# A change to a kernel

A Trainium2 kernel in raw Bass. Each change is traced through the code before it is run; then its result is given, and at the end why.

## The inputs

From the reference program:

~~~python
D_MODEL = 2048
BATCH = 1
SEQ = 512
DEPTH = 1
DEC_BATCH = 8
DEC_SEQ = 4
PAST_LEN = 256
PAGE_SIZE = 128
N_META = 16
HEAD_DIM = 128
GDN_HEADS = 8
FOX_HEADS = 8
GDN_WIDTH = GDN_HEADS * HEAD_DIM
FOX_WIDTH = FOX_HEADS * HEAD_DIM
MIX_WIDTH = GDN_WIDTH + FOX_WIDTH
CONV_W = 4
GDN_CONV_DIM = 3 * GDN_WIDTH
GDN_CHUNK = 64
FOX_BLOCK = 128
PEER_HEADS = 8
PEER_KEYS = 128
PEER_EXPERTS = PEER_KEYS * PEER_KEYS
PEER_DKEY = 256
PEER_HALF = PEER_DKEY // 2
PEER_TOPK = 16
PEER_BLOCK = 128
EPS = 1e-6
IN_SIZES = (GDN_CONV_DIM, GDN_HEADS, GDN_HEADS, GDN_WIDTH, 3 * FOX_WIDTH, FOX_HEADS, FOX_WIDTH)
IN_COLS = GDN_CONV_DIM + 2 * GDN_HEADS + GDN_WIDTH + 3 * FOX_WIDTH + FOX_HEADS + FOX_WIDTH
kernel_name = 'hybrid_gdn_fox_peer_step'
~~~

The reference program's inputs, by name, type and shape:

~~~text
x_prompt: float32 [1, 512, 2048]
x_sample: float32 [8, 4, 2048]
cache_k: float32 [1, 20, 128, 8, 128]
cache_v: float32 [1, 20, 128, 8, 128]
cache_logf: float32 [1, 20, 128, 8]
state_gdn: float32 [1, 8, 8, 128, 128]
state_conv: float32 [1, 8, 3, 3072]
page_table: int32 [8, 2]
meta_tokens: float32 [16, 2048]
norm_mix: float32 [1, 2048]
w_in: float32 [1, 2048, 8216]
conv_w: float32 [1, 4, 3072]
gdn_a_log: float32 [1, 8]
gdn_dt_bias: float32 [1, 8]
gdn_onorm: float32 [1, 128]
fox_f_bias: float32 [1, 8]
fox_qnorm: float32 [1, 128]
fox_knorm: float32 [1, 128]
fox_onorm: float32 [1, 128]
w_out: float32 [1, 2048, 2048]
norm_ffn: float32 [1, 2048]
peer_w_query: float32 [1, 2048, 2048]
peer_sub_keys: float32 [1, 2, 128, 128]
peer_u: float32 [1, 16384, 2048]
peer_v: float32 [1, 16384, 2048]
~~~

## The kernel

This version passes the check below. Parts that the changes do not touch are left out, as marked.

~~~python
from contextlib import ExitStack
import numpy as np
import concourse.bass as bass
from concourse import mybir
ALU = mybir.AluOpType
ACT = mybir.ActivationFunctionType
AX_X = mybir.AxisListType.X
F32 = mybir.dt.float32
I32 = mybir.dt.int32
U32 = mybir.dt.uint32
P = 128
D = 2048
KT = D // P
HEADS = 8
HD = 128
NB, NQ = 8, 4
NS = NB * NQ
# ... lines 18 to 20 left out
NPK = T0 + NP
# ... lines 22 to 24 left out
PAGES = 16
EPS = 1e-6
TOPK = 16
# ... lines 28 to 46 left out
        self.samples = base == 0
        self.seq = base - NS
        self.own = slice(slot, slot + self.n)
# ... lines 50 to 70 left out
    upto, after = [(row <= col) & same0, row <= col], [(row > col) & same0, row > col]
# ... lines 72 to 97 left out
    at, places = 0, {}
# ... lines 99 to 104 left out
        self.engine, self.sem, self.h, self.per, self.n = engine, sem, h, per, 0
# ... lines 106 to 128 left out
def build(nc, ins, outs):
    with ExitStack() as ctx:
# ... lines 131 to 139 left out
        scr = {
            "c": nc.dram_tensor("c_scratch", (2, HEADS, NPK), F32, kind="Internal").ap(),
            "xi": nc.dram_tensor("xi_scratch", (NPK, D), F32, kind="Internal").ap(),
            "w": nc.dram_tensor("w_scratch", (8 * HEADS, P, KT, HD), F32, kind="Internal").ap(),
# ... lines 144 to 149 stand in the diff
            mem[name] = stack.enter_context(nc.sbuf_tensor(name, shape, dt))
        mem["lead"] = Lead(nc, ctx)
# ... lines 152 to 161 left out
        with ExitStack() as first:
            keep(first, "const_first", [P, width - lasting])
            keep(first, "logf_past", [P, PAGES, HEADS])
# ... lines 165 to 188 left out
    sem = {n: ctx.enter_context(nc.semaphore(f"{tag}_{n}")) for n in names.split() if n not in POOL_DMA}
# ... lines 190 to 205 left out
    for n, shape in psums.items():
# ... lines 207 to 223 left out
def norm_and_gates(nc, ins, outs, mem, scr, group, stream, quota):
    cst, xnT = mem["cst"], mem["xnT"]
    T, own, samples = group.n, group.own, group.samples
    ctx, sem, buf = phase(
        nc, mem["gathering"], f"norm_{group.tag}",
        "const_in first_in vec_rows_in narrow_in bias_in pages_in x_in0 x_in1 x_squared x_root x_scaled x_turned "
        "x_evac vec_turned vecs_ready narrow_done narrow_copied gate_order act_order logf_ready c_done c_ready "
        "stored c_stored rows_ready past_in g_ready zeroed logf0_ready",
        {
# ... lines 233 to 247 left out
    with ctx:
# ... lines 249 to 255 left out
        def _(sp):
            if samples:
# ... lines 258 to 266 left out
                ):
                    sp.dma_start(buf["vec_rows"][r:r + src.shape[0], :], src).then_inc(sem["vec_rows_in"], 16)
            for i in range(T):
# ... lines 270 to 273 left out
                if i == 1:
                    sp.dma_start(buf["w_narrow"][:, :, 0:16], w_in[:, :, C_A:C_Z]).then_inc(sem["narrow_in"], 16)
                    sp.dma_start(buf["w_narrow"][:, :, 16:24], w_in[:, :, C_F:C_OG]).then_inc(sem["narrow_in"], 16)
                    for j, n in enumerate(("gdn_dt_bias", "fox_f_bias", "gdn_a_log")):
                        sp.dma_start(bias[:, j, :], ins[n][0].partition_broadcast(P)).then_inc(sem["bias_in"], 16)
# ... lines 279 to 301 left out
        def _(pool):
            if samples:
# ... lines 304 to 308 left out
                pool.wait_ge(sem["past_in"], 16 * PAGES)
            share.gather(pool)
        @block.scalar
        def _(act):
# ... lines 313 to 330 left out
            nc.scalar.activation(beta_all[:, own], narrow[:, :, 8:16], ACT.Tanh, scale=0.5).then_inc(sem["act_order"], 1)
# ... lines 332 to 335 left out
        def _(dve):
# ... lines 337 to 384 left out
            nc.vector.tensor_scalar(beta_all[:, own], beta_all[:, own], 0.5, 0.5, ALU.mult, ALU.add).then_inc(sem["g_ready"], 1)
# ... lines 386 to 430 left out
                    nc.tensor.matmul(out, logf_all[:, j, :], cst("ones"), start=False, stop=False)
                if s > 0:
                    last = nc.tensor.matmul(out, logf0[:], cst("ones"), start=False, stop=True)
# ... lines 434 to 449 left out
def segment_mark(j, step):
    return 12.5 * (j - 3) + 12.5 * step / KT
# ... lines 452 to 455 left out
def heads(nc, ins, outs, mem, scr, group, stream, quota):
    cst, xnT, vecs, mixT = mem["cst"], mem["xnT"], mem["vecs"], mem["mixT"]
    T, N, TW, samples = group.n, group.cols, group.wide, group.samples
    SR = NB * (NQ + CONV - 1) if samples else 0
# ... lines 460 to 462 left out
    NTOT = (NB if samples else 0) + T
    KS = 2 * P + NS
    keys = KA if samples else KW
# ... lines 466 to 472 stand in the diff
        nc, mem["gathering"], f"heads_{group.tag}",
        " ".join(f"w_in{s}" for s in range(W)) + " projected evacuated "
# ... lines 475 to 481 left out
        "rows_ready gs_out gp_out cs_out cp_out kept passed "
        "f_done f_cleared f_order f_squared f_sums_q f_sums_k f_root_q f_root_k f_inverted f_k_normed "
# ... lines 484 to 490 stand in the diff
            **({"w": ([P, W - 2, KT, HD],)} if W > 2 else {}),
            "raw": ([P, 3, RAW],), "th_root": ([P, max(3 * N, 2 * TW)],),
# ... lines 493 to 498 left out
            **({"hist": ([NB * 3, 3, HD],), "state": ([P, NB, HD],), "sout": ([P, NB, HD],), "apart": ([P, 2, NB, NS],),
                "um": ([P, HD],), "ub": ([P, NB, HD],)} if samples else {}),
            "f_qkvT": ([P, 2, 3, TW],), "f_th": ([P, N],), "gz2": ([P, N],),
            "f_root": ([P, 2, TW],), "f_kN": ([P, T, HD],), "f_vN": ([P, T, HD],),
            "cq": ([2, N],), "ck": ([2, keys],), "gains": ([P, 1],),
# ... lines 504 to 510 stand in the diff
        },
        {**{f"pj{i}": [P, BANK] for i in range(PJ)}, "R1": [P, 2 * BANK], "R2": [P, BANK],
         "F1": [P, BANK], "F2": [P, BANK if samples else 2 * BANK]},
    )
    yX, th_root, f_root = buf["yX"], buf["th_root"], buf["f_root"]
    buf.update(th=th_root[:, 0:3 * N].rearrange("p (s c) -> p s c", s=3),
               root=th_root[:, 0:2 * TW].rearrange("p (s c) -> p s c", s=2), sq=buf["qke"], A=buf["EN"], oN=buf["gU"],
               y=yX[:, :, 0:N], X=yX[:, 0, :].rearrange("p (t c) -> p t c", t=T),
               XT=yX[:, 1, :].rearrange("p (t c) -> p t c", t=T), QT=yX[:, 2, :].rearrange("p (t c) -> p t c", t=T),
               f_sqo=f_root[:, 0, :].rearrange("p (t c) -> p t c", t=T), f_sq=f_root)
    buf.update(sqo=buf["QT"])
    B = type("Buffers", (), buf)
    pj, R1, R2, F = [buf[f"pj{i}"] for i in range(PJ)], B.R1, B.R2, (B.F2, B.F1) if samples else (B.F1, B.F2)
# ... lines 524 to 526 left out
    gap = P - group.rows[0]
    whole = N // P
# ... lines 529 to 535 stand in the diff
        return tile[:].rearrange("p t c -> p (t c)")
    def tiles(region):
        return region[:, 0:TW].rearrange("p (t c) -> p t c", t=T)
    def cols(tile_cols, width=P):
        return tile_cols[:].unsqueeze(2).to_broadcast([P, T, width])
# ... lines 541 to 543 left out
    def sample_raw(s):
        return B.raw[:, s, 0:SR].rearrange("p (b j) -> p b j", b=NB)
# ... lines 546 to 554 left out
    def state_out(h, t):
        if samples and t == T - 1:
            return mem["S_kept"][:, h, :]
# ... lines 558 to 563 stand in the diff
            parts = [(0, VM, own[:, NS:NS + VM])] + ([(VM, end, own[:, P:P + end - VM])] if t else [])
        else:
            parts = [(0, KA, B.kT_kept[:]), (KA, min(end, BANK), own[:, 0:min(end, BANK) - KA])]
            if end > BANK:
                parts.append((BANK, end, own[:, BANK - KA:end - KA]))
# ... lines 569 to 578 left out
    with ctx:
        block = ctx.enter_context(nc.Block(no_gpsimd_drain=mem["gathering"]))
        @block.sync
        def _(sp):
            def weights():
# ... lines 584 to 594 left out
                for s in range(2):
# ... lines 596 to 598 left out
                    lead.load(sp, s, lead.rows[:, s, :].rearrange("p (k c) -> p k c", c=GW),
                              ins["w_out"][0].rearrange("(k p) c -> p k c", p=P)[:, half, 0:GW] if samples
                              else scr["w_out"][0][:, half, :])
# ... lines 602 to 605 left out
                sp.dma_start(B.state[:], ins["state_gdn"][0, :, h].rearrange("b k v -> k b v")).then_inc(sem["state_in"], 16)
            def cached():
# ... lines 608 to 618 stand in the diff
                for h in range(HEADS):
                    at, n = 100.0 * h, h + 1
# ... lines 621 to 641 left out
            def fox():
                yield -90.0
                sp.wait_ge(sem["f_cleared"], 5)
                for h in range(HEADS):
# ... lines 646 to 648 left out
                    sp.dma_start(B.cq[0:1, :], scr["c"][0, h:h + 1, group.base:group.base + N]).then_inc(sem["c_rows"], 16)
                    sp.dma_start(B.ck[1:2, :], scr["c"][1, h:h + 1, NS:NS + keys]).then_inc(sem["c_rows"], 16)
                    if samples:
                        yield at + 6
                        sp.wait_ge(sem["f_k_normed"], n)
                        for a, b, place in key_parts(h, T - 1):
                            sp.dma_start(scr["kT"][h, :, a:b], place).then_inc(sem["k_kept"], 16)
                        yield at + 9
                        sp.wait_ge(sem["f_v_copied"], n)
# ... lines 658 to 663 stand in the diff
                            a, b = blocks[j]
                            sp.dma_start(B.v_kept[0:b - a, j, :], scr["v"][h, a:b, :]).then_inc(sem["kept_in"], 16)
                        yield at + 9
                        for out, rows, own in ((kp, B.f_kN, "k"), (vp, B.f_vN, "v")):
                            sp.wait_ge(sem[f"f_{own}_copied"], n)
                            end = group.seq + whole * P
                            sp.dma_start(out[group.seq:end, h, :].rearrange("(t p) d -> p t d", p=P), rows[:, 0:whole, :]
                                         ).then_inc(sem[f"{own}_kept"], 16)
                            sp.dma_start(out[end:KW, h, :], rows[0:KW - end, whole, :]).then_inc(sem[f"{own}_kept"], 16)
# ... lines 673 to 682 left out
        def _(pe):
            ident, ones = cst("ident"), cst("ones")
# ... lines 685 to 698 left out
            def gdn():
                for h in range(HEADS):
# ... lines 701 to 711 left out
                        nc.tensor.matmul(R2[:, t * P:(t + 1) * P], tcst("after", t), B.gU[:, t, :], start=True, stop=False)
# ... lines 713 to 717 left out
                    nc.tensor.matmul(R1[:, 0:TW], ones, wide(B.gU), start=True, stop=True).then_inc(sem["upto_done"], 1)
# ... lines 719 to 721 left out
                        nc.tensor.matmul(R2[:, t * P:(t + 1) * P], B.gU[:, t, :], tcst("after", t), start=True, stop=False)
# ... lines 723 to 727 left out
                        nc.tensor.matmul(R1[:, t:t + 1], tcst("after", t), B.gcol[:, t:t + 1], start=True, stop=True)
                    nc.tensor.matmul(R1[:, 8:8 + NTOT], ones, B.gsel[:], start=True, stop=True).then_inc(sem["tails_done"], 1)
# ... lines 730 to 737 left out
                    nc.tensor.matmul(R2[:, 0:TW], ones, B.sq[:, 0, :], start=True, stop=True).then_inc(sem["squares_done"], 1)
# ... lines 739 to 741 left out
                    nc.tensor.matmul(R1[:, 0:TW], ones, B.sq[:, 1, :], start=True, stop=True).then_inc(sem["sums_done"], 1)
# ... lines 743 to 789 left out
                    for t in range(T):
                        c, step = slice(t * P, (t + 1) * P), at + 77 + ROUND * t
# ... lines 792 to 812 left out
                        if samples and t == 0:
# ... lines 814 to 820 left out
                            nc.tensor.matmul(R2[:, c], ones[0:1, :], zeros, start=False, stop=True).then_inc(sem["o_done"], 1)
# ... lines 822 to 838 left out
                    for t, (a, b) in enumerate(group.tiles):
                        last = nc.tensor.transpose(R2[:, a:b], B.oN[0:b - a, t, :], ident[0:b - a, 0:b - a])
# ... lines 841 to 862 stand in the diff
                later = past[:, :, 1:2].to_broadcast([P, NB, NQ])
                for page in (1, 0):
                    out = B.F1[:, page * NS:(page + 1) * NS].rearrange("p (b q) -> p b q", b=NB)
                    nc.tensor.matmul(out, cst("after", P, 2 * P), past[:, :, page:page + 1].to_broadcast([P, NB, NQ]),
# ... lines 867 to 892 stand in the diff
                nc.tensor.matmul(sums, B.f_vN[0:NS, 0, :], B.sPT[0:NS, 2 * NS:], start=True, stop=False)
                for b in range(NB):
                    for page in range(2):
                        last = nc.tensor.matmul(sums[:, NQ * b:NQ * (b + 1)], B.vc[:, 2 * b + page, :],
# ... lines 897 to 903 stand in the diff
                for h in range(HEADS):
                    at, n, qkv = fox_mark(h), h + 1, B.f_qkvT[:, h % 2]
# ... lines 906 to 908 left out
                    for region, i, name in ((B.F1, 0, "f_sums_q"), (B.F2, 1, "f_sums_k")):
                        nc.tensor.matmul(region[:, 0:TW], ones, B.f_sq[:, i, :], start=True, stop=True).then_inc(sem[name], 1)
# ... lines 911 to 913 left out
                    for t in range(T):
                        last = nc.tensor.transpose(B.F2[:, t * P:(t + 1) * P], qkv[:, 2, t * P:(t + 1) * P], ident)
                    if samples:
                        last = nc.tensor.transpose(B.F2[0:VM, 3 * P:3 * P + HD], qkv[:, 2, NS:NS + VM], ident)
                    last.then_inc(sem["f_v_turned"], 1)
                    yield at + 7
                    pe.wait_ge(sem["f_root_q"], n)
                    pe.wait_ge(sem["f_k_normed"], n)
# ... lines 922 to 927 stand in the diff
                        t, R, r = i - 1, F[i % 2], group.rows[i - 1]
                        q = slice(t * P, t * P + r)
                        a0, b0 = group.tiles[t]
                        if i == 1:
                            pe.wait_ge(sem["c_rows"], n * 32)
                            pe.wait_ge(sem["f_q_normed"], n)
                            if not samples:
                                pe.wait_ge(sem["f_k_copied"], n)
                                pe.wait_ge(sem["f_v_copied"], n)
# ... lines 937 to 955 left out
                    for i in range(1, T + 1):
                        t, R, r, step = i - 1, F[i % 2], group.rows[i - 1], at + START + EACH * (i - 1)
# ... lines 958 to 964 left out
                        out, own = R[0:r, 0:HD], blocks_of(t)
# ... lines 966 to 979 left out
        def _(act):
            def evacuations():
                for j in range(SEGMENTS):
# ... lines 983 to 1008 left out
                    if samples:
                        act.dma_start(scr["w"][j], slot(j)).then_inc(sem[f"w_packed{j % W}"], 16)
            def gdn():
                for h in range(HEADS):
# ... lines 1013 to 1057 left out
                    nc.scalar.copy(wide(B.XT), R1[:, 0:TW]).then_inc(sem["XT_ready"], 1)
# ... lines 1059 to 1071 left out
            def stored(own, h):
# ... lines 1073 to 1075 left out
                if h > 0 and (own == "v" or not samples):
                    act.wait_ge(sem[f"{own}_kept"], 32 * h)
            def fox():
                for h in range(HEADS):
                    at, n, qkv = fox_mark(h), h + 1, B.f_qkvT[:, h % 2]
# ... lines 1081 to 1083 left out
                    nc.scalar.activation(B.f_sq[:], qkv[:, 0:2, :], ACT.Square).then_inc(sem["f_squared"], 1)
# ... lines 1085 to 1095 left out
                    if samples:
                        nc.scalar.copy(B.vM[:], B.F2[0:VM, 3 * P:3 * P + HD])
                    nc.scalar.copy(wide(B.f_vN), B.F2[:, 0:TW]).then_inc(sem["f_v_copied"], 1)
                    yield at + 8
                    act.wait_ge(sem["f_k_turned"], n)
# ... lines 1101 to 1116 stand in the diff
                        t, R, r, step = i - 1, F[i % 2], group.rows[i - 1], at + START + EACH * (i - 1)
                        own = blocks_of(t)
                        yield step + 0.3 * EACH
# ... lines 1120 to 1122 left out
                        nc.scalar.activation(B.Pb[0:r, i % 2, 0:own[-1][1]], R[0:r, 0:own[-1][1]], ACT.Exp,
                                             bias=B.pmax[0:r, t:t + 1], accum_out=B.den[0:r, t:t + 1]).then_inc(sem["f_exped"], 1)
                        yield step + 0.65 * EACH
# ... lines 1126 to 1129 left out
                        while j < len(own):
# ... lines 1131 to 1158 left out
        def _(dve):
# ... lines 1160 to 1163 left out
            def gdn():
# ... lines 1165 to 1169 left out
                for h in range(HEADS):
# ... lines 1171 to 1243 left out
                    nc.vector.scalar_tensor_tensor(B.gz[:], B.gz[:], 1.0, B.zT[:], ALU.add, ALU.mult).then_inc(sem["gate_ready"], 1)
# ... lines 1245 to 1269 left out
                    nc.vector.tensor_tensor(B.X[:], cst("ident").unsqueeze(1).to_broadcast([P, T, P]), B.X[:], ALU.subtract
                                            ).then_inc(sem["X_ready"], 1)
                    for l in range(1, LV + 1):
                        yield at + 32 + 8 * (l - 1)
                        dve.wait_ge(sem["QT_done"], h * LV + l)
                        nc.vector.tensor_tensor(B.QT[:], tiles(R1), cst("levels", l * P, (l + 1) * P).unsqueeze(1)
                                                .to_broadcast([P, T, P]), ALU.mult).then_inc(sem["QT_masked"], 1)
# ... lines 1277 to 1286 left out
                    for t in range(T):
                        c, step = slice(t * P, (t + 1) * P), at + 77 + ROUND * t
# ... lines 1289 to 1294 left out
                        nc.vector.scalar_tensor_tensor(B.vN[0:r, t, :], R1[0:r, c], B.nbcol[0:r, t:t + 1], B.vN[0:r, t, :],
                                                       ALU.mult, ALU.add).then_inc(sem["w_ready"], 1)
# ... lines 1297 to 1311 left out
                        nc.vector.scalar_tensor_tensor(state_out(h, t), state_in(h, t), B.tails[:, 8 + NTOT - T + t:9 + NTOT - T + t],
                                                       R1[:, 768:896], ALU.mult, ALU.add).then_inc(sem["S_ready"], 1)
                    if samples:
# ... lines 1315 to 1317 left out
                        nc.vector.tensor_tensor(B.sout[:].rearrange("p b v -> p (b v)"), B.sout[:].rearrange("p b v -> p (b v)"),
                                                R1[:], ALU.add).then_inc(sem["state_out_ready"], 1)
# ... lines 1320 to 1329 left out
            def fox():
# ... lines 1331 to 1341 left out
                for h in range(HEADS):
                    at, n, qkv = fox_mark(h), h + 1, B.f_qkvT[:, h % 2]
                    order = Counter(dve, sem["f_order"], n, 20)
                    for i, w, gain in ((1, "k", vecs[:, V_FK:V_FK + 1]), (0, "q", B.gains[:])):
                        yield at + 5.5 + 0.4 * (1 - i)
                        dve.wait_ge(sem["f_inverted"], h * 2 + 2 - i)
                        nc.vector.scalar_tensor_tensor(qkv[:, i, :], qkv[:, i, :], gain, B.f_root[:, i, :], ALU.mult, ALU.mult
                                                       ).then_inc(sem[f"f_{w}_normed"], 1)
                    if samples:
                        yield at + 8
                        order.mark(nc.vector.tensor_copy(B.lcol[:], mem["logf_all"][:, 0, h:h + 1]))
                        order.mark(nc.vector.tensor_copy(B.lpast[:], mem["logf_past"][:, :, h]))
# ... lines 1354 to 1378 stand in the diff
                    def gate():
                        dve.wait_ge(sem["evacuated"], segment(h, F_OG) + 1)
                        nc.vector.tensor_scalar(B.gz2[:], B.f_th[:], 0.5, 0.5, ALU.mult, ALU.add).then_inc(sem["f_gate_ready"], 1)
                    def maximum(i):
                        r, end = group.rows[i - 1], blocks_of(i - 1)[-1][1]
                        dve.wait_ge(sem["f_scores"], h * T + i)
                        nc.vector.tensor_reduce(B.pmax[0:r, i - 1:i], F[i % 2][0:r, 0:end], AX_X, ALU.max, negate=True
                                                ).then_inc(sem["f_maxed"], 1)
                    for i in range(1, T + 1):
                        t, r, step = i - 1, group.rows[i - 1], at + START + EACH * (i - 1)
                        if i == 1:
                            yield step + 0.15 * EACH
                            maximum(1)
                            yield step + 0.25 * EACH
# ... lines 1393 to 1422 left out
        def _(pool):
            def gdn():
                for h in range(HEADS):
# ... lines 1426 to 1440 left out
                    nc.gpsimd.tensor_tensor(B.apart[:], B.qke[:, :, 0:NS].unsqueeze(2).to_broadcast([P, 2, NB, NS]),
                                            cst("batch_cols").rearrange("p (b c) -> p b c", b=NB).unsqueeze(1)
                                            .to_broadcast([P, 2, NB, NS]), ALU.mult).then_inc(sem["grown_apart"], 1)
# ... lines 1444 to 1452 left out
            def fox():
                for h in range(HEADS):
                    at, n = fox_mark(h), h + 1
                    yield at + 10
                    pool.wait_ge(sem["f_k_copied"], n)
                    pool.wait_ge(sem["f_v_copied"], n)
                    alone(pool, sem["passed"])
                    for out, row, rows, own in ((kp, ks, B.f_kN, "k"), (vp, vs, B.f_vN, "v")):
                        for t in range(T):
# ... lines 1462 to 1467 stand in the diff
                    pool.wait_ge(sem[name], 16 * HEADS)
            share.gather(pool)
class Stream:
# ... lines 1471 to 1514 left out
        def sb(name, shape, dt=F32):
# ... lines 1516 to 1520 left out
        self.sem = {n: ctx.enter_context(nc.semaphore(f"ex_{n}")) for n in
                    ("consumed", "activated", "weighed", "spread", "admitted", "folded", "staged")}
# ... lines 1523 to 1561 left out
        at = s.at + (g - s.first) * TOPK + k
# ... lines 1563 to 1566 left out
        at = s.at + (g - s.first) * TOPK
# ... lines 1568 to 1609 left out
    def sums_out(self, pool, s):
# ... lines 1611 to 1617 left out
        for r, part in enumerate(s.out):
# ... lines 1619 to 1621 left out
            pool.dma_start(part.y_rows, source[part.on, :], accum_op=ALU.add).then_inc(self.sem["y_out"], 16)
# ... lines 1623 to 1634 left out
    def stage_sums(self, act):
        for n, s in enumerate(self.folding):
# ... lines 1637 to 1639 left out
            self.nc.scalar.copy(self.sums[0:rows, n, :], self.fold[0:rows, :]).then_inc(self.sem["staged"], 1)
# ... lines 1641 to 1655 left out
    def take(self, dve, upto):
        nc = self.nc
        for i in range(self.taken, min(upto, self.items)):
# ... lines 1659 to 1672 left out
            else:
# ... lines 1674 to 1682 left out
                else:
                    before = self.v_item(g, k - 1) if k > 0 else self.v_item(g - 1, TOPK - 1)
                    dve.wait_ge(self.sem["consumed"], before + 1)
                    nc.vector.scalar_tensor_tensor(y, ring, wt, y, ALU.mult, ALU.add).then_inc(self.sem["consumed"], 1)
# ... lines 1687 to 1703 left out
def mix_out(nc, ins, mem, scr, group, stream, quota):
    mixT, hres = mem["mixT"], mem["hres"]
    STEPS = D // GW
    ctx, sem, buf = phase(
        nc, mem["gathering"], f"out_{group.tag}", "w_in0 w_in1 w_packed0 w_packed1 lead_packed x_in group_done group_added gain_in",
        {"w": ([P, 2, KT, GW],)}, {"acc": [P, group.n, 512]},
    )
# ... lines 1711 to 1714 left out
    with ctx:
# ... lines 1716 to 1721 left out
        def _(sp):
            for i, (rows, source) in parts:
                sp.dma_start(hres[rows, i, :], source).then_inc(sem["x_in"], 16)
            for c in range(1, STEPS):
# ... lines 1726 to 1731 left out
                if c == 2:
                    sp.dma_start(mem["gain"][:], ins["norm_ffn"][0].partition_broadcast(P)).then_inc(sem["gain_in"], 16)
# ... lines 1734 to 1759 left out
        def _(act):
            if group.samples:
                act.wait_ge(lead.landed[0], ready[0])
                act.wait_ge(lead.landed[1], ready[1])
                act.dma_start(scr["w_out"][0], first).then_inc(sem["lead_packed"], 16)
            for c in range(1, STEPS if group.samples else 0):
                act.wait_ge(sem[f"w_in{c % 2}"], 16 * ((c + 1) // 2))
                act.dma_start(scr["w_out"][c], w[:, c % 2]).then_inc(sem[f"w_packed{c % 2}"], 16)
# ... lines 1768 to 1782 left out
def ffn_norm(nc, ins, outs, mem, scr, group, stream, quota):
    cst, hres, xiT, skT = mem["cst"], mem["hres"], mem["xiT"], mem["skT"]
    T = group.n
    ctx, sem, buf = phase(
        nc, mem["gathering"], f"ffn_{group.tag}",
        "keys_in squared rooted reciprocals normed turned copied h_out xi_out0 xi_out1 keys_turned keys_copied",
        {"xi": ([P, 2, D],), "sq": ([P, D],), "ss": ([P, T],), "rt": ([P, T],), "rs": ([P, T],),
         "keys": ([P, 2, P],)},
        {"turn": [P, 4, 512], "kps": [P, 2, P]},
    )
    B = type("Buffers", (), buf)
    share = Share(stream, quota, T)
    with ctx:
        block = ctx.enter_context(nc.Block(no_gpsimd_drain=mem["gathering"]))
        @block.sync
        def _(sp):
# ... lines 1799 to 1805 left out
            for i, (a, b) in enumerate(group.tiles):
                sp.wait_ge(sem["normed"], i + 1)
                sp.dma_start(scr["xi"][group.base + a:group.base + b], B.xi[0:b - a, i % 2, :]).then_inc(sem[f"xi_out{i % 2}"], 16)
# ... lines 1809 to 1865 left out
                    last = nc.tensor.transpose(B.kps[:, s, :], B.keys[:, s, :], cst("ident"))
                last.then_inc(sem["keys_turned"], 1)
def route(nc, ins, mem, scr, group, stream, quota):
    cst, xiT, skT = mem["cst"], mem["xiT"], mem["skT"]
    T, N = group.n, group.cols
    ctx, sem, buf = phase(
        nc, mem["gathering"], f"route_{group.tag}",
        "w_in0 w_in1 w_in2 w_in3 w_packed0 w_packed1 w_packed2 w_packed3 projected0 projected1 query_copied0 query_copied1 scored0 scored1 scores_copied0 scores_copied1 "
        "scores_read cleared dve_passed dve_order tabled picked best_found negated exped routed",
        {"w": ([P, 2, KT, P],), "q": ([P, 2, N],), "q_fold": ([P, 2, P],), "sc": ([P, T, 2, KEYS],), "top": ([P, T, 2, TOPK],),
         "at": ([P, T, 2, TOPK], U32), "table": ([P, 2, T, TOPK + 1],), "cand": ([P, T, CANDS],),
# ... lines 1877 to 1882 left out
    B = type("Buffers", (), buf)
# ... lines 1884 to 1899 left out
    with ctx:
# ... lines 1901 to 1919 left out
        def _(pe):
            for h in range(HEADS):
# ... lines 1922 to 1933 left out
                for s in range(2):
                    pe.wait_ge(sem[f"query_copied{s}"], h + 1)
                    if h >= 1:
                        pe.wait_ge(sem[f"scores_copied{s}"], h)
# ... lines 1938 to 1943 left out
        def _(act):
            act.wait_ge(sem["cleared"], 2)
            for h in range(HEADS):
                T = len(tiles_of(h))
                share.gelu(act, h * PARTS)
                for s in range(2):
# ... lines 1950 to 1959 left out
                    if group.samples:
                        j = 2 * h + s
                        act.dma_start(scr["w_q"][j], slot(j)).then_inc(sem[f"w_packed{j % 4}"], 16)
                for s in range(2):
# ... lines 1964 to 1968 left out
                    last.then_inc(sem[f"scores_copied{s}"], 1)
# ... lines 1970 to 1975 left out
                nc.scalar.copy(B.table[:, 1, 0:T, 0:TOPK], B.at[:, 0:T, 1, :]).then_inc(sem["tabled"], 1)
# ... lines 1977 to 1986 left out
        def _(dve):
# ... lines 1988 to 2009 left out
            for h in range(HEADS):
# ... lines 2011 to 2013 left out
                own = slice(group.slot, group.slot + T)
                share.take(dve, h * PARTS + 1)
                for s in range(2):
                    dve.wait_ge(sem[f"scores_copied{s}"], h + 1)
# ... lines 2018 to 2048 left out
                for s in range(2):
                    n = TOPK + 1 - s
                    hot, shape = B.hot[:, 0:T, :, 0:n], [P, T, TOPK, n]
# ... lines 2052 to 2110 left out
    for name, shape in _OUTS.items():
# ... lines 2112 to 2115 left out
~~~

## The check

Each version is built for the chip and then run in the instruction-level simulator with its race detector on. The run must end, and the outputs must be finite and agree with the reference within bounds. A version can fail by a data race, a semaphore race, a deadlock, NaN or inf, wrong values, a read of memory that it has not written, or a refusal by the build. The simulator fills memory that was never written with NaN and refuses most reads of bytes that still belong to an earlier tile.

## Change 1, to the kernel above

~~~diff
--- before.py
+++ after.py
@@ -144,6 +144,7 @@
             "w_out": nc.dram_tensor("w_out_scratch", (8, P, KT, 256), F32, kind="Internal").ap(),
             "w_q": nc.dram_tensor("w_q_scratch", (2 * HEADS, P, KT, P), F32, kind="Internal").ap(),
             "kT": nc.dram_tensor("kT_scratch", (HEADS, P, KA), F32, kind="Internal").ap(),
+            "q": nc.dram_tensor("q_scratch", (HEADS, NS * HD), F32, kind="Internal").ap(),
             "v": nc.dram_tensor("v_scratch", (HEADS, KA, HD), F32, kind="Internal").ap(),
         }
         def keep(stack, name, shape, dt=F32):
@@ -466,7 +467,7 @@
     blocks = [(EDGES[i], EDGES[i + 1]) for i in range(group.slot + T)]
     VM = FIRST.rows[0] - NS
     W, PJ = (5, 3) if samples else (2, 2)
-    PAGE_SETS = 4
+    SPLIT = NB // 2
     lead = mem["lead"]
     ready = list(lead.counts)
     ctx, sem, buf = phase(
@@ -484,7 +485,7 @@
         "f_q_normed f_k_turned f_v_turned f_k_copied f_v_copied f_gate_ready f_maxed f_scores f_exped f_P_turned f_P_copied "
         "f_o_done f_o_copied f_o_sums f_o_root f_oN_ready f_oT_done c_rows k_kept v_kept "
         + "".join(f"w_packed{s} " for s in range(W) if samples)
-        + ("past_turned past_even past_odd columns_ready past_scores scores_copied new_scores "
+        + ("q_turned q_rows q_kept q_wide pool_products vector_products summed columns_ready past_scores scores_copied new_scores "
            "s_max s_exp sP_turned sP_copied s_out s_outT s_rows s_normal k_past v_past "
            "k_out0 k_out1 v_out0 v_out1 ks_out vs_out" if samples else "kept_in"),
         {
@@ -504,7 +505,8 @@
             "Pb": ([P, 2, keys],), "PT": ([P, len(blocks), P],), "pmax": ([P, T],), "den": ([P, T],), "rec": ([P, T],),
             "f_oN": ([P, T, HD],), "f_oms": ([P, T],), "f_ort": ([P, T],), "f_ors": ([P, T],),
             **({"vM": ([VM, HD],), "lcol": ([P, 1],), "lpast": ([P, PAGES],), "lU": ([P, P],),
-                "kc": ([P, PAGES, HD],), "vc": ([P, PAGES, HD],),
+                "kc": ([P, PAGES, HD],), "vc": ([P, PAGES, HD],), "q_row": ([NS, HD],), "q_all": ([P, NS, HD],),
+                "product": ([P, 3, 2, NQ, HD],), "sK": ([P, 2, NS],),
                 "sT": ([P, 2 * NS],), "sP": ([NS, KS],), "sPT": ([P, 3 * NS],),
                 "sO": ([P, NS],), "sN": ([NS, HD],), "smax": ([NS, 1],), "sden": ([NS, 1],), "srec": ([NS, 1],)}
                if samples else {"kT_kept": ([P, KA],), "v_kept": ([P, FIRST.n, HD],)}),
@@ -529,7 +531,7 @@
     SEGMENTS = 8 * HEADS
     share = Share(stream, quota, max(quota, 1))
     ROUND = 20.0 / T
-    START, EACH = (40.0, 48.0 / T) if samples else (22.0, 64.0 / T)
+    START, EACH = (52.0, 38.0 / T) if samples else (22.0, 64.0 / T)
     def slot(j):
         return lead.tile[:, j % W] if j % W < 2 else B.w[:, j % W - 2]
     def wide(tile):
@@ -558,6 +560,10 @@
         return B.S[:, t, :]
     def blocks_of(t):
         return blocks[:group.slot + t + 1]
+    def products(b):
+        shape = [P, 2, NQ, HD]
+        return (B.kc[:, 2 * b:2 * b + 2, :].unsqueeze(2).to_broadcast(shape),
+                B.q_all[:, NQ * b:NQ * (b + 1), :].unsqueeze(1).to_broadcast(shape))
     def key_parts(h, t):
         end, own = blocks[group.slot + t][1], B.f_qkvT[:, h % 2, 1, :]
         if samples:
@@ -608,11 +614,15 @@
                 physical = [sp.value_load(mem["pages"][0:1, i:i + 1], min_val=0, max_val=ins["cache_k"].shape[1] - 1)
                             for i in range(PAGES)]
                 for h in range(HEADS):
-                    for own, buffer, used, step in (("k", B.kc, "past_scores", 36.0), ("v", B.vc, "s_out", 44.0)):
+                    for own, buffer, step in (("k", B.kc, 36.0), ("v", B.vc, 46.0)):
                         for i in range(PAGES):
                             yield fox_mark(h - 1) + step + 0.5 * i
                             if h > 0 and i == 0:
-                                sp.wait_ge(sem[used], h)
+                                if own == "k":
+                                    sp.wait_ge(sem["pool_products"], SPLIT * h)
+                                    sp.wait_ge(sem["vector_products"], (NB - SPLIT) * h)
+                                else:
+                                    sp.wait_ge(sem["s_out"], h)
                             sp.dma_start(buffer[:, i, :], ins[f"cache_{own}"][0][bass.ds(physical[i], 1), :, h, :]
                                          .rearrange("n p d -> (n p) d")).then_inc(sem[f"{own}_past"], 16)
             def gdn():
@@ -658,6 +668,16 @@
                         for j in range(T):
                             a, b = blocks[j]
                             sp.dma_start(scr["v"][h, a:b, :], values_of(j)).then_inc(sem["v_kept"], 16)
+                        yield at + 9.5
+                        sp.wait_ge(sem["q_rows"], n)
+                        sp.dma_start(scr["q"][h].rearrange("(q d) -> q d", d=HD), B.q_row[:]).then_inc(sem["q_kept"], 16)
+                        yield at + 12
+                        sp.wait_ge(sem["q_kept"], 16 * n)
+                        if h > 0:
+                            sp.wait_ge(sem["pool_products"], SPLIT * h)
+                            sp.wait_ge(sem["vector_products"], (NB - SPLIT) * h)
+                        sp.dma_start(B.q_all[:].rearrange("p q d -> p (q d)"), scr["q"][h].partition_broadcast(P)
+                                     ).then_inc(sem["q_wide"], 16)
                     else:
                         sp.dma_start(B.kT_kept[:], scr["kT"][h]).then_inc(sem["kept_in"], 16)
                         for j in range(FIRST.n):
@@ -841,22 +861,10 @@
                     last.then_inc(sem["oT_done"], 1)
             def sampled(h, at):
                 n, q0 = h + 1, B.f_qkvT[:, h % 2, 0, :]
-                yield at + 9
-                for i in range(PAGE_SETS):
-                    if i == 2:
-                        yield at + 12.5
-                    if i == 0:
-                        pe.wait_ge(sem["k_past"], n * 16 * PAGES)
-                    if i < 2:
-                        pe.wait_ge(sem[("f_k_copied", "f_v_copied")[i]], n)
-                    else:
-                        pe.wait_ge(sem[("past_even", "past_odd")[i % 2]], h * 2 + 1)
-                    for j in range(4):
-                        last = nc.tensor.transpose((B.F1, B.F2)[i % 2][:, j * P:(j + 1) * P], B.kc[:, 4 * i + j, :], ident)
-                    last.then_inc(sem["past_turned"], 1)
                 yield at + 17
-                pe.wait_ge(sem["past_even"], 2 * n)
-                pe.wait_ge(sem["past_odd"], 2 * n)
+                pe.wait_ge(sem["f_k_copied"], n)
+                pe.wait_ge(sem["f_v_copied"], n)
+                pe.wait_ge(sem["q_rows"], n)
                 pe.wait_ge(sem["columns_ready"], n)
                 pe.wait_ge(sem["f_q_normed"], n)
                 past = B.lpast[:].rearrange("p (b n) -> p b n", n=2)
@@ -867,26 +875,23 @@
                                      start=True, stop=False)
                     if page == 0:
                         nc.tensor.matmul(out, ones, later, start=False, stop=False)
-                    nc.tensor.matmul(B.F1[:, page * NS:(page + 1) * NS], ones, B.lU[:, 0:NS], start=False, stop=False)
-                    for b in range(NB):
-                        last = nc.tensor.matmul(B.F1[:, page * NS + NQ * b:page * NS + NQ * (b + 1)], B.kc[:, 2 * b + page, :],
-                                                q0[:, NQ * b:NQ * (b + 1)], start=False, stop=(b == NB - 1))
+                    last = nc.tensor.matmul(B.F1[:, page * NS:(page + 1) * NS], ones, B.lU[:, 0:NS], start=False, stop=True)
                 last.then_inc(sem["past_scores"], 1)
                 new = B.F2[0:NS, 2 * P:KS]
                 nc.tensor.matmul(new, q0[:, 0:NS], B.f_qkvT[:, h % 2, 1, 0:NS], start=True, stop=False)
                 nc.tensor.matmul(new, B.lU[:, 0:NS], cst("after", 0, NS), start=False, stop=False)
                 nc.tensor.matmul(new, ident[:, 0:NS], cst("causal0"), start=False, stop=True)
-                yield at + 20.5
+                yield at + 32.5
                 pe.wait_ge(sem["scores_copied"], n)
                 for page in range(2):
                     last = nc.tensor.transpose(B.F2[0:NS, page * P:(page + 1) * P], B.sT[:, page * NS:(page + 1) * NS], ident)
                 last.then_inc(sem["new_scores"], 1)
-                yield at + 26
+                yield at + 38
                 pe.wait_ge(sem["s_exp"], n)
                 for page in range(2):
                     nc.tensor.transpose(B.F1[:, page * NS:(page + 1) * NS], B.sP[:, page * P:(page + 1) * P], ident[0:NS, 0:NS])
                 nc.tensor.transpose(B.F1[0:NS, 2 * NS:3 * NS], B.sP[:, 2 * P:], ident[0:NS, 0:NS]).then_inc(sem["sP_turned"], 1)
-                yield at + 30
+                yield at + 42
                 pe.wait_ge(sem["sP_copied"], n)
                 pe.wait_ge(sem["v_past"], n * 16 * PAGES)
                 sums = B.F1[:, 2 * P:2 * P + NS]
@@ -897,7 +902,7 @@
                                                 B.sPT[:, page * NS + NQ * b:page * NS + NQ * (b + 1)],
                                                 start=False, stop=(b == NB - 1 and page == 1))
                 last.then_inc(sem["s_out"], 1)
-                yield at + 35
+                yield at + 47
                 pe.wait_ge(sem["s_outT"], n)
                 nc.tensor.transpose(B.F2[0:NS, 0:HD], B.sO[:], ident).then_inc(sem["s_rows"], 1)
             def fox():
@@ -922,6 +927,9 @@
                     for t in range(T):
                         last = nc.tensor.transpose(B.F1[:, t * P:(t + 1) * P], qkv[:, 1, t * P:(t + 1) * P], ident)
                     last.then_inc(sem["f_k_turned"], 1)
+                    if samples:
+                        pe.wait_ge(sem["f_q_normed"], n)
+                        nc.tensor.transpose(B.F1[0:NS, 3 * P:3 * P + HD], qkv[:, 0, 0:NS], ident).then_inc(sem["q_turned"], 1)
                     if samples:
                         yield from sampled(h, at)
                     def scores(i):
@@ -1101,16 +1109,15 @@
                     stored("k", h)
                     nc.scalar.copy(wide(B.f_kN), B.F1[:, 0:TW]).then_inc(sem["f_k_copied"], 1)
                     if samples:
-                        for i in (0, 2):
-                            yield at + 10.5 + 1.75 * i
-                            act.wait_ge(sem["past_turned"], h * PAGE_SETS + i + 1)
-                            nc.scalar.copy(B.kc[:, 4 * i:4 * i + 4, :].rearrange("p n c -> p (n c)"), B.F1[:]
-                                           ).then_inc(sem["past_even"], 1)
-                        yield at + 24
+                        act.wait_ge(sem["q_turned"], n)
+                        if h > 0:
+                            act.wait_ge(sem["q_kept"], 16 * h)
+                        nc.scalar.copy(B.q_row[:], B.F1[0:NS, 3 * P:3 * P + HD]).then_inc(sem["q_rows"], 1)
+                        yield at + 36
                         act.wait_ge(sem["s_max"], n)
                         nc.scalar.activation(B.sP[:], B.F2[0:NS, 0:KS], ACT.Exp, bias=B.smax[:], accum_out=B.sden[:]
                                              ).then_inc(sem["s_exp"], 1)
-                        yield at + 33
+                        yield at + 45
                         act.wait_ge(sem["s_out"], n)
                         nc.scalar.copy(B.sO[:], B.F1[:, 2 * P:2 * P + NS]).then_inc(sem["s_outT"], 1)
                     for i in range(1, T + 1):
@@ -1354,25 +1361,37 @@
                         order.wait()
                         nc.vector.tensor_scalar(B.lU[:], cst("upto", 0, P), B.lcol[:], None, ALU.mult
                                                 ).then_inc(sem["columns_ready"], 1)
-                        for i in (1, 3):
-                            yield at + 9.3 + 1.75 * i
-                            dve.wait_ge(sem["past_turned"], h * PAGE_SETS + i + 1)
-                            nc.vector.tensor_copy(B.kc[:, 4 * i:4 * i + 4, :].rearrange("p n c -> p (n c)"), B.F2[:]
-                                                  ).then_inc(sem["past_odd"], 1)
-                        yield at + 19
+                        for i in range(SPLIT):
+                            b = NB - SPLIT + i
+                            yield at + 16 + 3.5 * i
+                            if i == 0:
+                                dve.wait_ge(sem["q_wide"], 16 * n)
+                                dve.wait_ge(sem["k_past"], n * 16 * PAGES)
+                            nc.vector.tensor_tensor(B.product[:, 2], *products(i), ALU.mult).then_inc(sem["vector_products"], 1)
+                            yield at + 17 + 3.5 * i
+                            dve.wait_ge(sem["vector_products"], SPLIT * h + i + 1)
+                            nc.vector.tensor_reduce(B.sK[:, :, NQ * i:NQ * (i + 1)], B.product[:, 2], AX_X, ALU.add
+                                                    ).then_inc(sem["summed"], 1)
+                            yield at + 19 + 3.5 * i
+                            dve.wait_ge(sem["pool_products"], SPLIT * h + i + 1)
+                            nc.vector.tensor_reduce(B.sK[:, :, NQ * b:NQ * (b + 1)], B.product[:, i % 2], AX_X, ALU.add
+                                                    ).then_inc(sem["summed"], 1)
+                        yield at + 31
                         dve.wait_ge(sem["past_scores"], n)
-                        nc.vector.tensor_copy(B.sT[:], B.F1[:, 0:2 * NS]).then_inc(sem["scores_copied"], 1)
-                        yield at + 22
+                        dve.wait_ge(sem["summed"], NB * n)
+                        nc.vector.tensor_tensor(B.sT[:], B.F1[:, 0:2 * NS], B.sK[:].rearrange("p n q -> p (n q)"), ALU.add
+                                                ).then_inc(sem["scores_copied"], 1)
+                        yield at + 34
                         dve.wait_ge(sem["new_scores"], n)
                         nc.vector.tensor_reduce(B.smax[:], B.F2[0:NS, 0:KS], AX_X, ALU.max, negate=True).then_inc(sem["s_max"], 1)
-                        yield at + 28
+                        yield at + 40
                         dve.wait_ge(sem["sP_turned"], n)
                         order.mark(nc.vector.tensor_copy(B.sPT[:, 0:2 * NS], B.F1[:, 0:2 * NS]))
                         nc.vector.tensor_copy(B.sPT[0:NS, 2 * NS:], B.F1[0:NS, 2 * NS:3 * NS]).then_inc(sem["sP_copied"], 1)
-                        yield at + 28.5
+                        yield at + 40.5
                         dve.wait_ge(sem["s_exp"], n)
                         order.mark(nc.vector.reciprocal(B.srec[:], B.sden[:]))
-                        yield at + 37
+                        yield at + 49
                         order.wait()
                         dve.wait_ge(sem["s_rows"], n)
                         nc.vector.tensor_scalar(B.sN[:], B.F2[0:NS, 0:HD], B.srec[:], None, ALU.mult).then_inc(sem["s_normal"], 1)
@@ -1462,6 +1481,15 @@
                             own_rows, place = group.seq_rows(t)
                             pool.dma_start(out[place, h, :], rows[own_rows, t, :]).then_inc(sem[f"{own}_out{t}"], 16)
                         pool.dma_start(row[:, h, :], rows[0:NS, 0, :]).then_inc(sem[f"{own}s_out"], 16)
+                    for i in range(SPLIT):
+                        yield at + 16 + 3.5 * i
+                        if i == 0:
+                            pool.wait_ge(sem["q_wide"], 16 * n)
+                            pool.wait_ge(sem["k_past"], n * 16 * PAGES)
+                        if SPLIT * h + i >= 2:
+                            pool.wait_ge(sem["summed"], 2 * (SPLIT * h + i - 1))
+                        nc.gpsimd.tensor_tensor(B.product[:, i % 2], *products(NB - SPLIT + i), ALU.mult
+                                                ).then_inc(sem["pool_products"], 1)
             if samples:
                 Marks(gdn(), fox()).run()
                 for name in ["cs_out", "gs_out", "ks_out", "vs_out"] + [f"{own}_out{t}" for own in "kv" for t in range(T)]:
~~~

### Trace

1. The hunks in order.
- `scr["q"]`: new DRAM scratch of (8, 4096) fp32.
- `PAGE_SETS` becomes `SPLIT = 4`.
- Semaphores: `past_turned past_even past_odd` go. `q_turned q_rows q_kept q_wide pool_products vector_products summed` come.
- Buffers: `q_row` [32,128], `q_all` [128,32,128], `product` [128,3,2,4,128], `sK` [128,2,32].
- `START, EACH` and several `yield` marks move.
- `products(b)`: broadcast views of `kc` and `q_all`.
- SP `cached`: the `kc` reload waits on the two product counts.
- SP `fox`: `q_row` goes to `scr["q"][h]`, then to `q_all`.
- PE `sampled`: the `kc` transposes and the `kc` matmuls go; the `lU` matmul closes the group.
- PE `fox`: new transpose into `F1[0:32, 384:512]`.
- ACT: copies that region to `q_row`; the `kc` copies go.
- DVE: products into `product[:, 2]`, reductions into `sK`, add into `sT`.
- Pool: products into `product[:, i % 2]`.

2. The new transpose on PE. `F1` is `[P, BANK]`, and the old code copied four pages from `B.F1[:]`, so it is 512 fp32 columns, one bank. PE runs the `k` transposes into `F1[:, t*P:(t+1)*P]`, then `last.then_inc(sem["f_k_turned"], 1)`. Next come `pe.wait_ge(sem["f_q_normed"], n)` and the transpose into `B.F1[0:NS, 3 * P:3 * P + HD]`. The passing `v` code puts its extra transpose at the same columns of `F2`, and the semaphores `k_out0 k_out1` give T = 2. So the `k` tiles hold columns 0 to 255 and the new output holds 384 to 511; the bytes are disjoint.

3. Who reads `F1` at that time? ACT runs `act.wait_ge(sem["f_k_turned"], n)`, `stored("k", h)`, then `nc.scalar.copy(wide(B.f_kN), B.F1[:, 0:TW])`. This read covers all 128 partitions, so it includes quadrant 0, which the new transpose writes (partitions 0 to 31). Is the transpose ordered against the copy?
- Before the copy: `f_k_turned` rises on the last `k` transpose, ahead of the new one. `q_turned` is awaited only after the copy. `stored("k", h)` waits on `k_kept` only `if h > 0 and (own == "v" or not samples)`, which is false for `k` with samples; lines 1073 to 1075 are left out.
- After the copy: PE's waits ahead of the transpose are `f_root_q`, `f_k_normed` and `f_q_normed`. The `f_k_copied` wait now stands in `sampled`, after the transpose. `f_q_normed` comes from DVE at mark 5.9, behind `f_inverted`, and does not follow the copy. Two context lines before the `k` transposes are not printed; a wait there on `f_k_copied` at n would be a cycle.

At h = 0, `f_k_turned` = 1 releases ACT while PE goes straight on to the transpose. The Trainium skill, "PSUM — Partial Sum Buffer", states that two engines on one bank and quadrant collide even at different columns. The passing `v` path avoids this by reassigning `last` to its extra transpose before `f_v_turned` rises. The new `k` path does not: a TensorE write and a ScalarE read of bank `F1`, quadrant 0, are unordered from head 0 on.

4. The `q` path. ACT waits `q_turned` ≥ n and, for h > 0, `q_kept` ≥ 16h before writing `q_row`; at h = 1 that is 16, the finished store of head 0. SP waits `q_rows` ≥ n, stores, waits `q_kept` ≥ 16n, then loads `q_all`. For h = 7 it first waits `pool_products` ≥ 28 and `vector_products` ≥ 28, all readers of head 6. One DMA is in flight per semaphore. PE waits `q_rows` ≥ n before its matmuls into `F1`. Each read has its writer.

5. The `kc` reload. Readers are now the eight products per head. The waits 4h and 4h cover them at h = 1 (4, 4) and h = 7 (28, 28). Both engines wait `k_past` ≥ 256n before the first product.

6. `product[:, 2]` on DVE. Trip i = 0: the product raises `vector_products` to 4h+1, the wait passes, the reduction reads slot 2 and raises `summed`. A second reduction reads slot 0. Trip i = 1: `tensor_tensor(B.product[:, 2], ...)` overwrites slot 2. In `fox`, between the read and this write stands only `dve.wait_ge(sem["pool_products"], SPLIT * h + i + 1)`. At g = 4h+i, Pool's trip g waited `summed` ≥ 2(g−1), which covers reductions of trips up to g−2 only. No semaphore ties the reduction of trip g to the write of trip g+1. The queue is in order and in `fox` one instruction intervenes, but this is a same-engine write after read with no semaphore in `fox` that ties the two. It is a second possible data race, later than step 3.

7. Pool's slots. At g = 2 Pool rewrites slot 0 and waits `summed` ≥ 2: both reductions of trip 0. At g = 4 (h = 1, i = 0) it waits ≥ 6, through trip 2, the last reader of slot 0. At g = 31 it waits ≥ 60, through trip 29, slot 1. All `summed` increments come from DVE in order. The slots are covered.

8. `sK` and `sT`. Columns 0 to 15 come from DVE's batches and 16 to 31 from Pool's, both pages. The add waits `summed` ≥ 8n and `past_scores` ≥ n. The next head's reductions follow DVE waits on `new_scores`, which PE raises after `scores_copied`, so the add has finished. The layout `page * NS + NQ * b + q` matches `F1[:, 0:64]`. `kc` untransposed holds keys on partitions and head dimension on the free axis, and the reduction over X gives the dot product the matmuls gave.

9. Cycles. On SP, head 1's `kc` reload has mark `fox_mark(0)` + 36 and needs head 0's products. Those need `q_wide`, issued at mark 12 of the `fox` loop, whose `at` is on a line left out. On DVE and Pool the marks alternate so that DVE's wait at 19+3.5i meets Pool's product at 16+3.5i, whose wait needs only trip g−2. The interleaving with `gdn` is in unprinted lines; the printed waits form no cycle.

10. Legality and space. Pool's operands are all SBUF with a partition and three free dimensions, the form of its `apart` product. The add reads one PSUM input. Growth per partition: `q_all` 16384, `product` 12288, `q_row` 512, `sK` 256, in all 29440 bytes. The total cannot be formed, because most buffers are left out; a refusal for space stays open but unproven.

11. Weighing. The bank conflict of step 3 is unordered on every schedule and is met at head 0, marks 7 to 8, before any product. The write after read of step 6 comes later and is of the same kind. Space is an unquantified risk that would come earlier, at the build. The forecast is a data race on bank `F1` between the `q` transpose and the `f_kN` copy.

Verdict before the run: it fails with a data race (chance of passing: 14 in 100).

### Result

The version failed with a data race.

~~~text
PsumBankConflict: PSUM bank conflict (core 0): Activation READ(heads_a_F1) and the earlier PE WRITE(heads_a_F1) both use PSUM bank 6, partitions 0-31, and nothing orders them: the earlier instruction is PE instruction #247 and engine Activation is only synchronized with PE instructions through #246.
Prior Instruction I-1838 :  PE Matmult wait:S[heads_a_f_q_normed]>=1 out=[dt.float32@heads_a_F1_set+384:[[512, 32], [1, 128]]] in=[dt.float32@const_set+1920:[[2334, 128], [1, 128]], dt.float32@heads_a_f_qkvT_set:[[1536, 128], [1, 32]]] start_tensor_calc=True stop_tensor_calc=True is_transpose=True tile_size=(128, 32) tile_position=(0, 0)  update:S[heads_a_q_turned]++1
Current Instruction I-4610 : ACT TensorCopy wait:S[heads_a_f_k_turned]>=1 out=[dt.float32@heads_a_f_kN_set:[[256, 128], [1, 256]]] in=[dt.float32@heads_a_F1_set:[[512, 128], [1, 256]]]  update:S[heads_a_f_k_copied]++1
~~~

## Trying a fix

Step 3 found it. PE instruction #247 is the `q` transpose, whereas ACT's `f_kN` copy is released at #246, the last `k` transpose. The `q` transpose must precede the one that raises `f_k_turned`. Step 6's unordered rewrite of `product[:, 2]` gets a `summed` wait too.

~~~diff
--- before.py
+++ after.py
@@ -925,10 +925,10 @@
                     pe.wait_ge(sem["f_root_q"], n)
                     pe.wait_ge(sem["f_k_normed"], n)
+                    if samples:
+                        pe.wait_ge(sem["f_q_normed"], n)
+                        nc.tensor.transpose(B.F1[0:NS, 3 * P:3 * P + HD], qkv[:, 0, 0:NS], ident).then_inc(sem["q_turned"], 1)
                     for t in range(T):
                         last = nc.tensor.transpose(B.F1[:, t * P:(t + 1) * P], qkv[:, 1, t * P:(t + 1) * P], ident)
                     last.then_inc(sem["f_k_turned"], 1)
-                    if samples:
-                        pe.wait_ge(sem["f_q_normed"], n)
-                        nc.tensor.transpose(B.F1[0:NS, 3 * P:3 * P + HD], qkv[:, 0, 0:NS], ident).then_inc(sem["q_turned"], 1)
                     if samples:
                         yield from sampled(h, at)
@@ -1368,4 +1368,5 @@
                                 dve.wait_ge(sem["q_wide"], 16 * n)
                                 dve.wait_ge(sem["k_past"], n * 16 * PAGES)
+                            dve.wait_ge(sem["summed"], 2 * (SPLIT * h + i))
                             nc.vector.tensor_tensor(B.product[:, 2], *products(i), ALU.mult).then_inc(sem["vector_products"], 1)
                             yield at + 17 + 3.5 * i
~~~

`f_k_turned` now follows all three transposes, so ACT's copy comes after every PE write to `F1`, and PE's next write there waits for `q_rows`. The `f_q_normed` wait stays in the same PE stretch, and DVE raises `f_q_normed` behind `f_inverted`, which does not follow that head's `k` transposes, so no new engine cycle appears. The DVE wait asks for 2g increments, all issued by earlier trips, and cannot block. No space is added. The left-out `gdn` lines could still hide a deadlock at the moved marks. Chance of passing: 81 in 100.

The patched version passed the check.

The run confirms that raising `f_k_turned` after the `q` transpose clears the reported conflict; it was not run on a chip. This cures the fault. "must precede" is too strong: raising `f_k_turned` on the `q` transpose would also serve. The `k` transposes and the `f_kN` copy now wait for `f_q_normed`, which gives up an overlap. The `q_turned` wait is now redundant, and no run tested the `summed` wait alone.

## Why change 1 failed

The rule comes from the Trainium skill, "PSUM — Partial Sum Buffer": two engines on one bank and quadrant collide even at different columns.

The original kernel had no `q` transpose in `F1`, and its `v` path raised `f_v_turned` on its extra transpose, the last write into `F2` before ACT's copies.

A chip would be harmed when the two overlap: that page reports a collision error and wrong data for colliding reads (not run here).

The trace in hindsight. Step 3 decided it, with the pair, bank, quadrant and head that the message names. One sentence of step 3 is false: "Two context lines before the `k` transposes are not printed". The printed kernel shows `pe.wait_ge(sem["f_root_q"], n)` and `pe.wait_ge(sem["f_k_normed"], n)` directly ahead of their loop. The conclusion of the step is not affected.

Step 2's inference T = 2 is confirmed by the 256 columns that the ACT copy reads. Step 3 leaned on left-out lines in `stored`; the message shows that they supply no order against the `q` transpose.

Step 9 rested on unprinted marks, and the patched version ran to its end. Step 10 rested on a total that could not be formed; the build succeeded, so space is settled. Step 6's sentence "No semaphore ties the reduction of trip g to the write of trip g+1" is true only of a head's second and third trips: after a head's fourth trip, DVE waits `summed` ≥ `NB * n` before the add, which covers that trip's reductions, and after the first, a wait of `gdn` on `X_ready` falls between the reduction of slot 2 and its rewrite in DVE's stream and covers that reduction. The unguarded rewrite of `product[:, 2]` within a head does not stand in the patched version; whether the checker would have reported it is not known, since no run tested it alone.

To carry over. When a change adds a TensorE write into a PSUM bank that another engine reads, check that the write is ordered either before the read, for example by a semaphore that the reader awaits and that rises on that write or a later one, or after the read has finished, even where the columns are disjoint. Only accesses to the same bank and quadrant need this.
